# A change to a kernel

A Trainium2 kernel in raw Bass. Each change is traced through the code before it is run; then its result is given, and at the end why.

## The inputs

From the reference program:

~~~python
D_MODEL = 1024
BATCH = 1
SEQ = 256
DEPTH = 2
HEAD_DIM = 64
A_HEADS = 8
A_KV_HEADS = 2
A_WIDTH = A_HEADS * HEAD_DIM
A_KV_WIDTH = A_KV_HEADS * HEAD_DIM
IDX_HEADS = 4
IDX_DIM = 64
IDX_SCALE = (IDX_HEADS * IDX_DIM) ** -0.5
TOPK_MAX = 256
POOL_WINDOWS = (2, 4, 8, 16)
POOL_GROUP = 128
POOL_WIDTH = POOL_GROUP * len(POOL_WINDOWS)
EVEN_MIX_WIDTH = A_WIDTH + POOL_WIDTH
EVEN_IN_COLS = A_WIDTH + 2 * A_KV_WIDTH + IDX_HEADS * IDX_DIM + IDX_DIM + IDX_HEADS + POOL_WIDTH
C_HEADS = 16
C_WIDTH = C_HEADS * HEAD_DIM
D_FF = -(-8 * D_MODEL // (3 * 256)) * 256
N_EVEN = (DEPTH + 1) // 2
N_ODD = DEPTH // 2
Q_BLOCK = 128
EPS = 1e-6
DEPTH_2 = 1
RET_HEADS = 4
RET_DK = 128
RET_DV = 256
RET_CHUNK = 128
ROPE_BASE = 10000.0
MOBA_HEADS = 8
MOBA_DH = 64
MOBA_BLOCK = 256
MOBA_TOPK = 3
MOBA_QBLOCK = 64
FFN_HIDDEN = ((8 * D_MODEL + 3 * 256 - 1) // (3 * 256)) * 256
RET_QK = RET_HEADS * RET_DK
RET_V = RET_HEADS * RET_DV
MOBA_W = MOBA_HEADS * MOBA_DH
RMS_EPS = 1e-6
def setup_inputs(seed=0):
    out = dict(first_inputs(seed))
    for name, value in second_inputs(seed + 1).items():
        if name != "x":
            out[name + "_2"] = value
    return out
def setup_inputs(seed=0):
    import zlib
    import numpy as np
    out = dict(_drawn_inputs(seed))
    spreads = {}
    factors = {'ev_q_norm_g': 5.926,
     'ev_k_norm_g': 5.84,
     'norm1_w_2': 6.104,
     'q_norm_w_2': 8.0,
     'k_norm_w_2': 8.0,
     'norm2_w_2': 5.477}
    for name, (base, spread) in spreads.items():
        noise = np.random.default_rng([zlib.crc32(name.encode()), seed]).standard_normal(out[name].shape)
        drawn = base * np.exp(spread * noise) if base else spread * noise
        out[name] = __import__('jax').numpy.asarray(drawn.astype(out[name].dtype))
    for name, factor in factors.items():
        out[name] = (out[name] * factor).astype(out[name].dtype)
    return out
~~~

## The kernel

This version passes the check below. Parts that the changes do not touch are left out, as marked.

~~~python
from contextlib import ExitStack
import concourse.bass as bass
from concourse import mybir
import numpy as np
F32 = mybir.dt.float32
F32R = mybir.dt.float32r
ALU = mybir.AluOpType
ACT = mybir.ActivationFunctionType
AX_X = mybir.AxisListType.X
P = 128
SEQ = 256
NT = SEQ // P
D = 1024
KD = D // P
HD = 64
FF = 2816
FC = 256
FSTEPS = FF // FC
# ... lines 19 to 24 left out
RET_HEADS = 4
RET_DV = 256
RET_SCALE = 128 ** -0.5
MASKED = -(2.0 ** 100)
TAKEN = -(2.0 ** 127)
TRI = P + SEQ
UNIT = 2048
RING = 3
SETS = SET_A, SET_B, SET_C = (0, 1), (2, 3), (4, 5)
TALL_MID = (2, 3, 4, 5)
TALL_ENDS, TALL_SPLIT = (6, 7, 0, 1), (0, 1, 4, 5)
XT_BANKS = ((6, 7), (2, 3))
# ... lines 37 to 42 stand in the diff
                  ("rope", NT * 2 * P), ("bands", 4 * TRI), ("decay", RET_HEADS * TRI)):
    CONST_COLS[_name] = (_at, _n)
    _at += _n
CONST_N = _at
def constants():
    c = np.zeros((P, CONST_N), np.float32)
    def put(name, a):
        at, n = CONST_COLS[name]
# ... lines 51 to 59 left out
    src, dst = t[:, None], t[None, :]
# ... lines 61 to 77 left out
def program(nc, x, norm_mix_g, norm_ffn_g, ev_w_in, ev_w_out, ev_q_norm_g, ev_k_norm_g, ev_pool_w,
# ... lines 79 to 83 left out
    units = []
    def add_wide(w, c0, n=512):
        at = len(units)
        units.extend([wide_src(w, c0, n, 0), wide_src(w, c0, n, 4)])
        return at
    def add_tall(w, pairs):
        at = len(units)
        for p in pairs:
            units.append([(j, D, w[(2 * p + j) * P:(2 * p + j + 1) * P, :]) for j in range(2)])
# ... lines 93 to 99 stand in the diff
    U_KI = add_wide(w0, 1024, KI_COLS)
    U_KVQI = add_wide(w0, 512)
    U_POOL = add_wide(w0, 1024 + KI_COLS)
    U_Q = add_wide(w0, 0)
    U_EOUT = add_tall(ev_w_out[0], (2, 3, 0, 1))
    U_FFN = [add_ffn()]
# ... lines 106 to 112 left out
    U_MOBA = add_tall(w_moba_out_2[0], range(2))
    U_RET = add_tall(w_ret_out_2[0], range(4))
# ... lines 115 to 120 stand in the diff
    NORMS = [k for k in range(7) if NORM_G[k] is not None]
    FFN_NORM = (1, 3, 6)
    with ExitStack() as ctx:
        def sb(name, shape, dt=F32):
            return ctx.enter_context(nc.sbuf_tensor(name, shape, dt))
        def sem(name):
            return ctx.enter_context(nc.semaphore(name))
        raw = sb("raw", [P, RING, UNIT])
        high = sb("high", [P, RING, UNIT], F32R)
        low = sb("low", [P, RING, UNIT], F32R)
        xs = sb("xs", [P, NT, D])
        xn = sb("xn", [P, NT, D])
        xh = sb("xh", [P, KD, SEQ], F32R)
        xl = sb("xl", [P, KD, SEQ], F32R)
# ... lines 135 to 142 stand in the diff
        identr = sb("identr", [P, P], F32R)
        selbias = sb("selbias", [P, TRI], F32R)
        poolw = sb("poolw", [P, 4, P])
        small = sb("small", [P, 256])
        psum = ctx.enter_context(nc.psum_tensor("psum", [P, 8, 512], F32))
        def const(name):
            at, n = CONST_COLS[name]
            return cst[:, at:at + n]
        ident = const("ident")
# ... lines 152 to 177 left out
        def x_rstd(k, t):
            return rstd[:, 2 * k + t:2 * k + t + 1]
        class Carve:
            def __init__(self, at=0):
                self.at = at
            def __call__(self, n):
                self.at += n
                assert self.at <= 14 * 1024, self.at
                return arena[:, self.at - n:self.at]
        def blocks(ap, n):
# ... lines 188 to 193 stand in the diff
        e_sq = blocks(take(NT * 512), NT)
        e_kk = blocks(take(NT * P), NT)
        e_kw = take(SEQ)[0:KI_COLS, :]
# ... lines 197 to 209 left out
        take = Carve()
# ... lines 211 to 220 left out
        take = Carve(SOFTMAX_END)
# ... lines 222 to 243 left out
        first_half_in = [sem(f"first_half_in{i}") for i in range(2)]
        first_half_high, first_half_low = sem("first_half_high"), sem("first_half_low")
        small_in = sem("small_in")
        landed = [sem(f"landed{i}") for i in range(RING)]
        high_ready, low_ready, unit_used = sem("high_ready"), sem("low_ready"), sem("unit_used")
# ... lines 249 to 252 left out
        xn_ready, xT_ready, xh_ready, xl_ready = sem("xn_ready"), sem("xT_ready"), sem("xh_ready"), sem("xl_ready")
        x_added = sem("x_added")
        wide_ready = [sem("wide_ready_a"), sem("wide_ready_b"), sem("wide_ready_c")]
        tall_part = sem("tall_part")
        silu_ready, hidden_ready = sem("silu_ready"), sem("hidden_ready")
# ... lines 258 to 263 stand in the diff
        kiT_ready, qiT_ready, kiT_copied, qiT_copied = sem("kiT_ready"), sem("qiT_ready"), sem("kiT_copied"), sem("qiT_copied")
# ... lines 265 to 285 left out
        def bank(b, c0=0, c1=512):
            return psum[:, b, c0:c1]
# ... lines 288 to 295 left out
        def nth(k, t, q):
            return 4 * k + (t + 2 * q if k == 0 else 2 * t + q) + 1
        FIRST_ORDER = ((0, 0), (1, 0), (0, 1), (1, 1))
        HALVED = (U_KVQI, U_KVQI + 1)
# ... lines 300 to 315 left out
        def chunk_done(eng, unit, t):
            if t:
                eng.wait_ge(unit_used, unit + 2)
# ... lines 319 to 339 stand in the diff
        Z_BEFORE = {6 + p: (p, p + 1) for p in range(0, 8, 2)}
        WEIGHTS_AT = {6 + p: p for p in range(8)}
        A_T_BEFORE = {7 + p: p for p in range(8)}
        PV_MID = {10: (0, 1), 11: (2, 3), 12: (4, 5), 14: (6, 7)}
        A_T_BANK = 6
# ... lines 345 to 353 left out
        TOPK_SCORED = IDX_HEADS + 2 * ROUNDS + 1 + IDX_HEADS
# ... lines 355 to 391 stand in the diff
            def load_consts(first, last, done):
                c0, c1 = CONST_COLS[first][0], sum(CONST_COLS[last])
                sp.dma_start(cst[:, c0:c1], consts[:, c0:c1]).then_inc(done, 16)
# ... lines 395 to 403 left out
            n = early
# ... lines 405 to 411 stand in the diff
            for t in range(NT):
                for h in range(2):
                    sp.wait_ge(x_added, 4 * 5 + 2 * t + h + 1)
                    sp.dma_start(out[0, t * P:(t + 1) * P, h * 512:(h + 1) * 512], xs[:, t, h * 512:(h + 1) * 512]).then_inc(stored, 16)
            sp.wait_ge(stored, 16 * 2 * NT)
        @block.gpsimd
        def _(pool):
# ... lines 419 to 447 left out
            def split_low(n):
                pool.wait_ge(high_ready, n + 1)
                pool.wait_ge(low_ready, n)
                nc.gpsimd.tensor_tensor(low[:, n % RING, :], raw[:, n % RING, :], high[:, n % RING, :].bitcast(F32), ALU.subtract
                                        ).then_inc(low_ready, 1)
# ... lines 453 to 471 left out
            for t in range(NT):
                pool.wait_ge(gn_var_ready, t + 1)
                nc.gpsimd.tensor_scalar(gn_var[:, t, :], gn_mv[:, t, :, 1], 1.0, GN_EPS,
                                        ALU.mult, ALU.add).then_inc(gn_step, 1)
                pool.wait_ge(gn_step, t + 1)
                nc.gpsimd.tensor_tensor(gn_rstd[:, t, :], gn_var[:, t, :], neg_half[:, 0:RET_HEADS],
                                        ALU.pow).then_inc(gn_rstd_ready, 1)
# ... lines 479 to 493 stand in the diff
                if n >= RING:
                    act.wait_ge(unit_used, n - RING + 1)
                nc.scalar.activation(high[:, r, 0:UNIT // 2], raw[:, r, 0:UNIT // 2], ACT.Copy).then_inc(first_half_high, 1)
                act.wait_ge(landed[r], 32 * (n // RING + 1) - 16)
                nc.scalar.activation(high[:, r, UNIT // 2:], raw[:, r, UNIT // 2:], ACT.Copy).then_inc(high_ready, 1)
# ... lines 499 to 553 left out
            def softmax_out(a, j):
                act.wait_ge(pv_ready, 4 * a + j + 1)
                nc.scalar.activation(blocks(mh[:, j, :], NT), pv_out(a, j, slice(None)), ACT.Copy).then_inc(pv_high, 1)
# ... lines 557 to 559 left out
            def pair_T(a, j):
                for e in range(2):
# ... lines 562 to 594 stand in the diff
                if q:
                    split_high(t)
                act.wait_ge(xT_ready, nth(0, t, q))
                nc.scalar.activation(xh[:, 4 * q:4 * q + 4, t * P:(t + 1) * P],
                                     bank(XT_BANKS[t][q]).rearrange("p (k n) -> p k n", k=4), ACT.Copy).then_inc(xh_ready, 1)
# ... lines 600 to 774 left out
            for n in range(U_WO, U_FFN[2]):
                split_high(n + 2)
            x_high(6, 5)
            split_high(U_FFN[2] + 2)
# ... lines 779 to 791 stand in the diff
                nc.vector.tensor_tensor(low[:, r, 0:UNIT // 2], raw[:, r, 0:UNIT // 2], high[:, r, 0:UNIT // 2].bitcast(F32),
                                        ALU.subtract).then_inc(first_half_low, 1)
                dve.wait_ge(high_ready, n + 1)
                nc.vector.tensor_tensor(low[:, r, UNIT // 2:], raw[:, r, UNIT // 2:], high[:, r, UNIT // 2:].bitcast(F32),
                                        ALU.subtract).then_inc(low_ready, 1)
# ... lines 797 to 821 left out
            def residual(unit, end, banks):
                def add(t, h):
                    tall_done(unit, end, t, h)
                    nc.vector.tensor_tensor(xs[:, t, half(h)], bank(banks[2 * t + h]), xs[:, t, half(h)], ALU.add
                                            ).then_inc(x_added, 1)
                return add
# ... lines 828 to 874 left out
            def softmax_out(a, j):
                dve.wait_ge(pv_high, 4 * a + j + 1)
                nc.vector.tensor_tensor(blocks(ml[:, j, :], NT), pv_out(a, j, slice(None)), blocks(mh[:, j, :].bitcast(F32), NT),
                                        ALU.subtract).then_inc(pv_low, 1)
# ... lines 879 to 881 left out
            def pair_norm(a, j):
                for e in range(2):
# ... lines 884 to 918 stand in the diff
                first_gained(t, q)
# ... lines 920 to 944 left out
            def step(ins):
                nonlocal steps
                steps += 1
                ins.then_inc(topk_step, 1)
                dve.wait_ge(topk_step, steps)
# ... lines 950 to 1144 left out
            add = ffn(2)
# ... lines 1146 to 1149 left out
        def _(pe):
            def three_products(out, n, k, cols, sh, sl, c0, c1, start, stop):
                wh, wl = slot_tile(high, n, k, cols)[:, c0:c1], slot_tile(low, n, k, cols)[:, c0:c1]
                nc.tensor.matmul(out, sh, wh, start=start, stop=False, skip_group_check=True)
                nc.tensor.matmul(out, sh, wl, start=False, stop=False, skip_group_check=True)
# ... lines 1155 to 1169 stand in the diff
                        kk = 4 * second + k
                        if halved and t == 0 and k == 2:
                            pe.wait_ge(low_ready, n + 1)
                        s = (slice(None), kk, slice(t * P, (t + 1) * P))
                        ins = three_products(bank(banks[t], 0, cols), n, k, cols, xh[s], xl[s], 0, cols,
                                             kk == 0, kk == KD - 1)
                    if second and t == 0:
                        ins.then_inc(done, 1)
                    if mid and t == 0:
                        mid()
                ins.then_inc(unit_used, 1)
            def wide(unit, second, cols=512, xk=None, mid=None):
                s = chunk_set(unit)
                wide_unit(unit + second, second, SETS[s], cols, wide_ready[s], xk=xk, mid=mid,
                          free=() if second else reads_before(unit))
            def tall_quarter(n, k0, t, k, start):
                s = (slice(None), k0 + k, slice(t * P, (t + 1) * P))
# ... lines 1187 to 1194 stand in the diff
                        wait_x(xk, t, k0 // 4)
                    for k, h in order:
                        s = (slice(None), k0 + k, slice(t * P, (t + 1) * P))
                        ins = three_products(bank(banks[2 * t + h]), n, k, D, sh[s], sl[s], h * 512, (h + 1) * 512,
                                             start and k == 0, stop and k == 1)
                        if stop and k == 1 and (t, h) != (1, 1):
                            ins.then_inc(tall_part, 1)
                            if late and (t, h) == (1, 0):
                                late()
                    if mid and t == 0:
                        mid()
                ins.then_inc(unit_used, 1)
            def transposes(dst_bank, srcs, done):
                for j, src in enumerate(srcs):
                    ins = nc.tensor.transpose(bank(dst_bank, j * P, (j + 1) * P), src, ident)
                ins.then_inc(done, 1)
# ... lines 1211 to 1214 left out
            XT_LATE, XT_BEFORE, XT_MID = ((0, 0), (0, 1)), ((1, 0),), ((1, 1),)
# ... lines 1216 to 1233 left out
            def softmax_pv(a, j, v):
                pe.wait_ge(probsT_copied, 8 * a + 2 * j + 2)
                for q, b, i in ((0, 0, 0), (1, 0, 1), (1, 1, 2)):
                    for e in range(2):
                        dst = pv_out(a, j, slice(e * HD, (e + 1) * HD))[:, q, :]
                        ins = nc.tensor.matmul(dst, v(b, e), probsT_of(a, j)[:, e, i * P:(i + 1) * P], start=i < 2, stop=i != 1,
                                               skip_group_check=True)
                ins.then_inc(pv_ready, 1)
# ... lines 1242 to 1270 stand in the diff
            for q in range(2):
                nc.tensor.matmul(bank(FIRST_GAIN_BANKS[q]), ones, gains[:, q * 512:(q + 1) * 512], start=True, stop=True
# ... lines 1273 to 1275 left out
            def index_unit(second):
# ... lines 1277 to 1279 left out
                dst = psum[0:KI_COLS, KW_BANK, 0:SEQ]
# ... lines 1281 to 1563 left out
~~~

## The check

Each version is built for the chip and then run in the instruction-level simulator with its race detector on. The run must end, and the outputs must be finite and agree with the reference within bounds. A version can fail by a data race, a semaphore race, a deadlock, NaN or inf, wrong values, a read of memory that it has not written, or a refusal by the build. The simulator fills memory that was never written with NaN and refuses most reads of bytes that still belong to an earlier tile.

## Change 1, to the kernel above

~~~diff
--- before.py
+++ after.py
@@ -37,6 +37,22 @@
 E_LB, M_LB = (0, 1), ((4, 5), (6, 7))
 KW_BANK, KW_T_BANK = 4, 5
 PT_BANK = 6
+PAIRS = (2, 5, 8)
+PLAIN = (0, 1, 4, 7, 10)
+def downs_within(p):
+    return (0, 1) if p == PAIRS[0] else (p - 2, p - 1, p - 3)
+def ffn_order():
+    order = [("U", 0, 0), ("U", 0, 1), ("U", 1, 0), ("U", 1, 1)]
+    for p in PAIRS:
+        w = [("D", c) for c in downs_within(p)]
+        order += [("P", p, 1), w[0], ("P", p, 5), w[1], ("P", p, 6)] + w[2:] + [("P", p, 2), ("P", p, 3)]
+        order += [("U", p + 2, 0), ("P", p, 7), ("U", p + 2, 1), ("P", p, 4)]
+    return order + [("D", c) for c in downs_within(FSTEPS)]
+FFN_ORDER = ffn_order()
+FFN_UNITS = len(FFN_ORDER)
+FFN_AT = {name: i for i, name in enumerate(FFN_ORDER)}
+DOWNS = [name[1] for name in FFN_ORDER if name[0] == "D"]
+DOWN_SEQ = {c: i for i, c in enumerate(DOWNS)}
 CONST_COLS = {}
 _at = 0
 for _name, _n in (("ident", P), ("causal", TRI), ("hold", TRI), ("keep", P),
@@ -93,7 +109,7 @@
         return at
     def add_ffn():
         at = len(units)
-        units.extend([None] * (3 * FSTEPS))
+        units.extend([None] * FFN_UNITS)
         return at
     w0 = ev_w_in[0]
     KI_COLS = HD + IDX_HEADS
@@ -115,6 +131,8 @@
     U_WO = add_tall(w_o_2[0], range(4))
     U_FFN.append(add_ffn())
     N_UNITS = len(units)
+    RING_UNITS = [n for n in range(N_UNITS) if not any(0 <= n - u < FFN_UNITS and FFN_ORDER[n - u][0] == "P" for u in U_FFN)]
+    RING_AT = {n: m for m, n in enumerate(RING_UNITS)}
     FFN_W = [(ffn_w1[0], ffn_w3[0], ffn_w2[0]), (ffn_w1[1], ffn_w3[1], ffn_w2[1]),
              (w_ffn_gate_2[0], w_ffn_up_2[0], w_ffn_down_2[0])]
     NORM_G = [norm_mix_g[0], norm_ffn_g[0], norm_mix_g[1], norm_ffn_g[1], norm1_w_2[0], None, norm2_w_2[0]]
@@ -135,8 +153,8 @@
         mh = sb("mh", [P, KD, SEQ], F32R)
         ml = sb("ml", [P, KD, SEQ], F32R)
         gains = sb("gains", [P, D])
-        gh = sb("gh", [P, 2, SEQ], F32R)
-        gl = sb("gl", [P, 2, SEQ], F32R)
+        gh = sb("gh", [P, 2, 2, SEQ], F32R)
+        gl = sb("gl", [P, 2, 2, SEQ], F32R)
         arena = sb("arena", [P, 14 * 1024])
         DECAY_AT = CONST_COLS["decay"][0]
         cst = sb("cst", [P, DECAY_AT])
@@ -188,6 +206,13 @@
             return ap.rearrange("p (t n) -> p t n", t=n)
         take = Carve()
         f_silu, f_hidden = blocks(take(NT * FC), NT), blocks(take(NT * FC), NT)
+        X11, X12, X22, X21, XT1, XT2 = (take(UNIT) for _ in range(6))
+        f_s1 = take(512)
+        f_diag = blocks(take(NT * P), NT)
+        f_ones = take(P)
+        f_x = XT1.rearrange("p (k n) -> p k n", k=KD)
+        f_sums = XT2.rearrange("p (s k n) -> p s k n", s=4, k=4)
+        f_C12, f_C22, f_C21, f_half = xn[:, 0, 0:512], xn[:, 0, 512:1024], xn[:, 1, 0:512], xn[:, 1, 512:512 + FC]
         take = Carve()
         probs, probsT = blocks(take(2 * TRI), 2), blocks(take(2 * TRI), 2)
         SOFTMAX_END = take.at
@@ -258,6 +283,12 @@
         hiddenT_ready, gh_ready, gl_ready = sem("hiddenT_ready"), sem("gh_ready"), sem("gl_ready")
         head_sq, head_sum, head_ms_ready = sem("head_sq"), sem("head_sum"), sem("head_ms_ready")
         head_rs_ready, head_normed = sem("head_rs_ready"), sem("head_normed")
+        x11_in, x12_in, x22_in, x21_in = sem("x11_in"), sem("x12_in"), sem("x22_in"), sem("x21_in")
+        t_ready, prep_step, rbc_ready = sem("t_ready"), sem("prep_step"), sem("rbc_ready")
+        sums_high, sums_low = sem("sums_high"), sem("sums_low")
+        s1_ready, s5_ready, u2_ready, u3_ready = sem("s1_ready"), sem("s5_ready"), sem("u2_ready"), sem("u3_ready")
+        c12_ready, c22_ready, c21_ready = sem("c12_ready"), sem("c22_ready"), sem("c21_ready")
+        pair_silu, pair_hidden = sem("pair_silu"), sem("pair_hidden")
         headT_ready, headT_copied = sem("headT_ready"), sem("headT_copied")
         kw_copied, kw_ready = sem("kw_copied"), sem("kw_ready")
         ki_copied, vqi_copied, idx_w_copied = sem("ki_copied"), sem("vqi_copied"), sem("idx_w_copied")
@@ -319,21 +350,30 @@
             else:
                 s = chunk_set(unit)
                 before = sum(1 for u, ss, _ in wide_chunks if ss == s and u < unit)
-                steps = (FSTEPS - 1) * sum(1 for u in U_FFN if u < unit) if s == 0 else 0
+                steps = (len(PLAIN) - 1) * sum(1 for u in U_FFN if u < unit) if s == 0 else 0
                 eng.wait_ge(wide_ready[s], before + steps + 1)
         def step_done(eng, f, c, t):
             if t:
-                eng.wait_ge(unit_used, U_FFN[f] + (3 * c + 1 if c_late(c) else 2))
+                eng.wait_ge(unit_used, U_FFN[f] + FFN_AT["U", c, 1] + 1)
             else:
                 ss = step_set(c)
                 before = sum(1 for u, s, _ in wide_chunks if s == ss and u < U_FFN[f])
-                eng.wait_ge(wide_ready[ss], before + ((FSTEPS - 1) * f + c if c_late(c) else f + 1))
+                eng.wait_ge(wide_ready[ss], before + ((len(PLAIN) - 1) * f + PLAIN.index(c) if c else f + 1))
         def step_set(c):
-            return 0 if c_late(c) else 2
-        def hidden_tile(first, last, c):
-            return last[:, 0:2, :] if isinstance(c, int) and c == FSTEPS - 1 else first[:]
-        def c_late(c):
-            return not isinstance(c, int) or c > 0
+            return 0 if c else 2
+        def plain_seq(f, c):
+            return len(PLAIN) * f + PLAIN.index(c)
+        def down_seq(f, c):
+            return FSTEPS * f + DOWN_SEQ[c]
+        def pair_seq(f, p):
+            return len(PAIRS) * f + PAIRS.index(p)
+        def hidden_of(c):
+            if c in PLAIN:
+                return f_hidden[:, 0, :], f_hidden[:, 1, :]
+            return (f_half, f_C21[:, 0:FC]) if c in PAIRS else (f_C12[:, 0:FC], f_C22[:, 0:FC])
+        def landed_count(n):
+            m = RING_AT[n]
+            return 32 * (m // RING + 1) - 16 * sum(1 for u in HALVED if u <= n and u % RING == m % RING)
         QK_T_BEFORE = {3: (0, 0), 5: (0, 1)}
         QK_T_MID = {7: (1, 0), 9: (1, 1)}
         QK_T_BANK = {(0, 0): 4, (0, 1): 6, (1, 0): 6, (1, 1): 6}
@@ -355,37 +395,65 @@
         block = ctx.enter_context(nc.Block())
         @block.sync
         def _(sp):
+            def ring_slot_free(n):
+                m = RING_AT[n]
+                if m >= RING:
+                    sp.wait_ge(low_ready, RING_UNITS[m - RING] + 1)
+                return m % RING
             def load(n):
-                if n >= RING:
-                    sp.wait_ge(low_ready, n - RING + 1)
+                r = ring_slot_free(n)
                 for k0, cols, src in units[n]:
                     rows = src.shape[0] // P
-                    dst = raw[:, n % RING, k0 * cols:(k0 + rows) * cols].rearrange("p (k c) -> p k c", k=rows)
-                    done = first_half_in[HALVED.index(n)] if n in HALVED and k0 == 0 else landed[n % RING]
+                    dst = raw[:, r, k0 * cols:(k0 + rows) * cols].rearrange("p (k c) -> p k c", k=rows)
+                    done = first_half_in[HALVED.index(n)] if n in HALVED and k0 == 0 else landed[r]
                     sp.dma_start(dst, src.rearrange("(k p) c -> p k c", p=P)).then_inc(done, 16)
-            def load_up(f, n, c, k0, after):
-                sp.wait_ge(low_ready, after)
-                dst = raw[:, n % RING, :].rearrange("p (k c) -> p k c", k=4)
+            def up_quarter(f, dst, c, second, done):
+                dst = dst.rearrange("p (k c) -> p k c", k=4)
                 for j in range(2):
-                    src = FFN_W[f][j][k0 * P:(k0 + 4) * P, bass.ds(c * FC, FC)]
-                    sp.dma_start(dst[:, :, j * FC:(j + 1) * FC], src.rearrange("(k p) c -> p k c", p=P)
-                                 ).then_inc(landed[n % RING], 16)
-            def load_down(f, n, c, after):
-                sp.wait_ge(low_ready, after)
+                    src = FFN_W[f][j][second * 4 * P:(second + 1) * 4 * P, c * FC:(c + 1) * FC]
+                    sp.dma_start(dst[:, :, j * FC:(j + 1) * FC], src.rearrange("(k p) c -> p k c", p=P)).then_inc(done, 16)
+            def load_up(f, c, second):
+                r = ring_slot_free(U_FFN[f] + FFN_AT["U", c, second])
+                up_quarter(f, raw[:, r, :], c, second, landed[r])
+            def load_down(f, c):
+                r = ring_slot_free(U_FFN[f] + FFN_AT["D", c])
                 for j in range(2):
-                    sp.dma_start(raw[:, n % RING, j * D:(j + 1) * D], FFN_W[f][2][bass.ds(c * FC + j * P, P), :]
-                                 ).then_inc(landed[n % RING], 16)
+                    sp.dma_start(raw[:, r, j * D:(j + 1) * D], FFN_W[f][2][c * FC + j * P:c * FC + (j + 1) * P, :]
+                                 ).then_inc(landed[r], 16)
             def load_ffn(f):
                 n0 = U_FFN[f]
-                load_up(f, n0, 0, 0, n0 - RING + 1)
-                load_up(f, n0 + 1, 0, 4, n0 + 1 - RING + 1)
-                n = n0 + 2
-                with sp.Fori(0, FSTEPS - 1) as i:
-                    load_up(f, n, i + 1, 0, n - RING + 1 + 3 * i)
-                    load_up(f, n + 1, i + 1, 4, n + 1 - RING + 1 + 3 * i)
-                    load_down(f, n + 2, i, n + 2 - RING + 1 + 3 * i)
-                n = n0 + 3 * FSTEPS - 1
-                load_down(f, n, FSTEPS - 1, n - RING + 1)
+                p = PAIRS[0]
+                load_up(f, 0, 0)
+                load_up(f, 0, 1)
+                load_up(f, 1, 0)
+                load_up(f, 1, 1)
+                sp.wait_ge(low_ready, ARENA_FREE[f])
+                up_quarter(f, X11, p, 0, x11_in)
+                up_quarter(f, X12, p + 1, 0, x12_in)
+                load_down(f, 0)
+                up_quarter(f, X22, p + 1, 1, x22_in)
+                up_quarter(f, X21, p, 1, x21_in)
+                load_down(f, 1)
+                for p in PAIRS:
+                    def after_low(i):
+                        sp.wait_ge(low_ready, n0 + FFN_AT["P", p, i] + 1)
+                    last = p == PAIRS[-1]
+                    load_up(f, p + 2, 0)
+                    if not last:
+                        after_low(5)
+                        up_quarter(f, X11, p + 3, 0, x11_in)
+                    load_up(f, p + 2, 1)
+                    load_down(f, p + 1)
+                    if not last:
+                        after_low(3)
+                        up_quarter(f, X22, p + 4, 1, x22_in)
+                        up_quarter(f, X21, p + 3, 1, x21_in)
+                    load_down(f, p + 2)
+                    if not last:
+                        after_low(7)
+                        up_quarter(f, X12, p + 4, 0, x12_in)
+                    load_down(f, p)
+            ARENA_FREE = (U_EOUT + 5, U_FFN[1] + 1, U_WO + 3)
             for t, q in FIRST_ORDER:
                 sp.dma_start(xs[:, t, q * 512:(q + 1) * 512], x[0, t * P:(t + 1) * P, q * 512:(q + 1) * 512]
                              ).then_inc(x_in[t][q], 16)
@@ -405,7 +473,7 @@
             while n < N_UNITS:
                 if n in U_FFN:
                     load_ffn(U_FFN.index(n))
-                    n += 3 * FSTEPS
+                    n += FFN_UNITS
                 else:
                     load(n)
                     n += 1
@@ -479,15 +547,18 @@
             row_rstd(6, 5)
         @block.scalar
         def _(act):
-            def split_high(n, i=0):
-                if isinstance(i, int) and n + 3 * i >= N_UNITS:
+            def split_high(n):
+                if n >= N_UNITS:
                     return
-                cols = sum(s.shape[0] // P * c for _, c, s in units[n]) if n < N_UNITS and units[n] else UNIT
-                act.wait_ge(landed[n % RING], 32 * (n // RING + 1) + 32 * i - 16 * sum(1 for u in HALVED if u <= n and u % RING == n % RING))
+                r = RING_AT[n] % RING
+                cols = sum(s.shape[0] // P * c for _, c, s in units[n]) if units[n] else UNIT
+                act.wait_ge(landed[r], landed_count(n))
                 if n >= RING:
-                    act.wait_ge(unit_used, n - RING + 1 + 3 * i)
-                nc.scalar.activation(high[:, n % RING, 0:cols], raw[:, n % RING, 0:cols], ACT.Copy
-                                     ).then_inc(high_ready, 1)
+                    act.wait_ge(unit_used, n - RING + 1)
+                nc.scalar.activation(high[:, n % RING, 0:cols], raw[:, r, 0:cols], ACT.Copy).then_inc(high_ready, 1)
+            def block_high(n, src):
+                act.wait_ge(unit_used, n - RING + 1)
+                nc.scalar.activation(high[:, n % RING, :], src, ACT.Copy).then_inc(high_ready, 1)
             def split_high_halves(n):
                 i, r = HALVED.index(n), n % RING
                 act.wait_ge(first_half_in[i], 16)
@@ -562,33 +633,92 @@
                     softmax_T(a, 2 * j + e)
             def ffn(f):
                 n0 = U_FFN[f]
+                r0, r1 = x_rstd(FFN_NORM[f], 0), x_rstd(FFN_NORM[f], 1)
                 def gated(c):
                     for t in range(NT):
                         step_done(act, f, c, t)
-                        if f or c_late(c):
-                            act.wait_ge(hidden_ready, 2 * (FSTEPS * f + c) - 1 + t)
+                        if plain_seq(f, c):
+                            act.wait_ge(hidden_ready, 2 * plain_seq(f, c) - 1 + t)
                         nc.scalar.activation(f_silu[:, t, :], bank(SETS[step_set(c)][t], 0, FC), ACT.Silu,
                                              scale=x_rstd(FFN_NORM[f], t)).then_inc(silu_ready, 1)
                 def hiddenT(c):
-                    act.wait_ge(hiddenT_ready, FSTEPS * f + c + 1)
-                    if (f or c_late(c)) and not (isinstance(c, int) and c == FSTEPS - 1):
-                        act.wait_ge(unit_used, n0 + 2 + 3 * c)
-                    nc.scalar.activation(hidden_tile(gh, mh, c), bank(6).rearrange("p (k n) -> p k n", k=2), ACT.Copy).then_inc(gh_ready, 1)
-                def step(c, i):
-                    split_high(n0 + 4, i)
-                    split_high(n0 + 5, i)
-                    hiddenT(c - 1)
-                    gated(c)
-                    split_high(n0 + 6, i)
-                split_high(n0 + 3)
+                    s = DOWN_SEQ[c]
+                    act.wait_ge(hiddenT_ready, down_seq(f, c) + 1)
+                    if s >= 2:
+                        act.wait_ge(unit_used, n0 + FFN_AT["D", DOWNS[s - 2]] + 1)
+                    nc.scalar.activation(gh[:, s % 2], bank(6).rearrange("p (k n) -> p k n", k=2), ACT.Copy).then_inc(gh_ready, 1)
+                def up(c, second):
+                    split_high(n0 + FFN_AT["U", c, second])
+                def down(c):
+                    split_high(n0 + FFN_AT["D", c])
+                def pair_product_done(p, i):
+                    act.wait_ge(unit_used, n0 + FFN_AT["P", p, i] + 1)
+                def high_b11(p):
+                    act.wait_ge(x11_in, 32 * pair_seq(f, p) + 32)
+                    block_high(n0 + FFN_AT["P", p, 1], X11)
+                def high_b21(p):
+                    act.wait_ge(x21_in, 32 * pair_seq(f, p) + 32)
+                    block_high(n0 + FFN_AT["P", p, 2], X21)
+                def high_b22(p):
+                    act.wait_ge(x22_in, 32 * pair_seq(f, p) + 32)
+                    block_high(n0 + FFN_AT["P", p, 3], X22)
+                def high_t(p, j):
+                    act.wait_ge(t_ready, 4 * pair_seq(f, p) + j)
+                    block_high(n0 + FFN_AT["P", p, (5, 6, 7, 4)[j - 1]], (XT1, XT2, X12, XT2)[j - 1])
+                def pair(p):
+                    g = pair_seq(f, p)
+                    w = downs_within(p)
+                    pair_product_done(p, 1)
+                    nc.scalar.activation(f_s1, bank(0), ACT.Copy, scale=r0).then_inc(s1_ready, 1)
+                    hiddenT(w[1])
+                    high_t(p, 1)
+                    down(w[1])
+                    high_t(p, 2)
+                    pair_product_done(p, 5)
+                    nc.scalar.activation(f_C22, bank(1), ACT.Copy).then_inc(s5_ready, 1)
+                    if p > PAIRS[0]:
+                        hiddenT(w[2])
+                        down(w[2])
+                    high_b21(p)
+                    high_b22(p)
+                    up(p + 2, 0)
+                    pair_product_done(p, 2)
+                    nc.scalar.activation(f_half, bank(0, 0, FC), ACT.Silu, scale=r0).then_inc(pair_silu, 1)
+                    high_t(p, 3)
+                    act.wait_ge(c12_ready, g + 1)
+                    nc.scalar.activation(f_C12[:, 0:FC], f_C12[:, 0:FC], ACT.Silu).then_inc(pair_silu, 1)
+                    up(p + 2, 1)
+                    high_t(p, 4)
+                    act.wait_ge(c22_ready, g + 1)
+                    nc.scalar.activation(f_C22[:, 0:FC], f_C22[:, 0:FC], ACT.Silu).then_inc(pair_silu, 1)
+                    if p < PAIRS[-1]:
+                        high_b11(p + 3)
+                    else:
+                        down(p + 1)
+                    gated(p + 2)
+                    hiddenT(p + 1)
+                    if p < PAIRS[-1]:
+                        down(p + 1)
+                    else:
+                        down(p + 2)
+                    act.wait_ge(c21_ready, g + 1)
+                    nc.scalar.activation(f_C21[:, 0:FC], f_C21[:, 0:FC], ACT.Silu).then_inc(pair_silu, 1)
+                up(1, 1)
                 act.wait_ge(rstd_ready, 2 * NORMS.index(FFN_NORM[f]) + 2)
                 gated(0)
-                step(1, 0)
-                with act.Fori(1, FSTEPS - 2) as i:
-                    step(i + 1, i)
-                step(FSTEPS - 1, FSTEPS - 2)
-                hiddenT(FSTEPS - 1)
-                split_high(n0 + 3 * FSTEPS + 1)
+                high_b11(PAIRS[0])
+                hiddenT(0)
+                act.wait_ge(prep_step, 9 * f + 9)
+                nc.scalar.activation(mh[:].rearrange("p k n -> p (k n)"), XT2, ACT.Copy).then_inc(sums_high, 1)
+                down(0)
+                gated(1)
+                for p in PAIRS:
+                    pair(p)
+                hiddenT(10)
+                down(8)
+                hiddenT(8)
+                split_high(n0 + FFN_UNITS)
+                split_high(n0 + FFN_UNITS + 1)
             act.dma_start(gains[P - 1:P, :], NORM_G[0].rearrange("(o n) -> o n", o=1)).then_inc(first_gain_in, 16)
             act.dma_start(ident, consts[:, 0:P]).then_inc(ident_in, 16)
             for t, q in FIRST_ORDER:
@@ -779,13 +909,17 @@
             ffn(2)
         @block.vector
         def _(dve):
-            def split_low(n, i=0):
-                if isinstance(i, int) and n + 3 * i >= N_UNITS:
+            def split_low(n):
+                if n >= N_UNITS:
                     return
-                cols = sum(s.shape[0] // P * c for _, c, s in units[n]) if n < N_UNITS and units[n] else UNIT
-                dve.wait_ge(high_ready, n + 1 + 3 * i)
-                nc.vector.tensor_tensor(low[:, n % RING, 0:cols], raw[:, n % RING, 0:cols],
+                cols = sum(s.shape[0] // P * c for _, c, s in units[n]) if units[n] else UNIT
+                dve.wait_ge(high_ready, n + 1)
+                nc.vector.tensor_tensor(low[:, n % RING, 0:cols], raw[:, RING_AT[n] % RING, 0:cols],
                                         high[:, n % RING, 0:cols].bitcast(F32), ALU.subtract).then_inc(low_ready, 1)
+            def block_low(n, src):
+                dve.wait_ge(high_ready, n + 1)
+                nc.vector.tensor_tensor(low[:, n % RING, :], src, high[:, n % RING, :].bitcast(F32), ALU.subtract
+                                        ).then_inc(low_ready, 1)
             def split_low_halves(n):
                 i, r = HALVED.index(n), n % RING
                 dve.wait_ge(first_half_high, i + 1)
@@ -884,35 +1018,136 @@
                     softmax_norm(a, 2 * j + e)
             def ffn(f):
                 n0 = U_FFN[f]
+                r0, r1 = x_rstd(FFN_NORM[f], 0), x_rstd(FFN_NORM[f], 1)
                 def gated(c):
                     for t in range(NT):
-                        dve.wait_ge(silu_ready, 2 * (FSTEPS * f + c) + t + 1)
-                        if f or c_late(c):
-                            dve.wait_ge(hiddenT_ready, FSTEPS * f + c)
+                        dve.wait_ge(silu_ready, 2 * plain_seq(f, c) + t + 1)
+                        if c:
+                            dve.wait_ge(hiddenT_ready, down_seq(f, PLAIN[PLAIN.index(c) - 1]) + 1)
                         nc.vector.scalar_tensor_tensor(out=f_hidden[:, t, :], in0=bank(SETS[step_set(c)][t], FC, 2 * FC),
                                                        scalar=x_rstd(FFN_NORM[f], t), in1=f_silu[:, t, :],
                                                        op0=ALU.mult, op1=ALU.mult).then_inc(hidden_ready, 1)
                 def hiddenT(c):
-                    dve.wait_ge(gh_ready, FSTEPS * f + c + 1)
-                    nc.vector.tensor_tensor(hidden_tile(gl, ml, c), bank(6).rearrange("p (k n) -> p k n", k=2),
-                                            hidden_tile(gh, mh, c).bitcast(F32),
+                    b = DOWN_SEQ[c] % 2
+                    dve.wait_ge(gh_ready, down_seq(f, c) + 1)
+                    nc.vector.tensor_tensor(gl[:, b], bank(6).rearrange("p (k n) -> p k n", k=2), gh[:, b].bitcast(F32),
                                             ALU.subtract).then_inc(gl_ready, 1)
-                def step(c, i):
-                    split_low(n0 + 4, i)
-                    split_low(n0 + 5, i)
-                    hiddenT(c - 1)
-                    gated(c)
-                    if isinstance(c, int) and c == FSTEPS - 1:
-                        hiddenT(c)
-                    split_low(n0 + 6, i)
-                split_low(n0 + 3)
+                def up(c, second):
+                    split_low(n0 + FFN_AT["U", c, second])
+                def down(c):
+                    split_low(n0 + FFN_AT["D", c])
+                def low_of(p, i):
+                    src = {1: X11, 2: X21, 3: X22, 4: XT2, 5: XT1, 6: XT2, 7: X12}[i]
+                    block_low(n0 + FFN_AT["P", p, i], src)
+                def pair_product_done(p, i):
+                    dve.wait_ge(unit_used, n0 + FFN_AT["P", p, i] + 1)
+                def t1(p):
+                    dve.wait_ge(x11_in, 32 * pair_seq(f, p) + 32)
+                    dve.wait_ge(x12_in, 32 * pair_seq(f, p) + 32)
+                    nc.vector.tensor_tensor(XT1, X12, X11, ALU.subtract).then_inc(t_ready, 1)
+                def t2(p):
+                    dve.wait_ge(x22_in, 32 * pair_seq(f, p) + 32)
+                    dve.wait_ge(t_ready, 4 * pair_seq(f, p) + 1)
+                    nc.vector.tensor_tensor(XT2, X22, XT1, ALU.subtract).then_inc(t_ready, 1)
+                def t3(p):
+                    nc.vector.tensor_tensor(X12, X22, X12, ALU.subtract).then_inc(t_ready, 1)
+                def t4(p):
+                    dve.wait_ge(x21_in, 32 * pair_seq(f, p) + 32)
+                    dve.wait_ge(t_ready, 4 * pair_seq(f, p) + 2)
+                    nc.vector.tensor_tensor(XT2, X21, XT2, ALU.subtract).then_inc(t_ready, 1)
+                def x_sums():
+                    at = 9 * f
+                    dve.wait_ge(rbc_ready, f + 1)
+                    dve.wait_ge(prep_step, at + 4)
+                    nc.vector.tensor_tensor(f_x, f_x, bank(7, 0, SEQ).unsqueeze(1).to_broadcast([P, KD, SEQ]), ALU.mult
+                                            ).then_inc(prep_step, 1)
+                    a11, a12, a21, a22 = (f_x[:, 4 * q:4 * q + 4, t * P:(t + 1) * P] for t in range(NT) for q in range(2))
+                    s1, s2, s3, s4 = (f_sums[:, i] for i in range(4))
+                    dve.wait_ge(prep_step, at + 5)
+                    nc.vector.tensor_tensor(s1, a21, a22, ALU.add).then_inc(prep_step, 1)
+                    nc.vector.tensor_tensor(s3, a11, a21, ALU.subtract).then_inc(prep_step, 1)
+                    dve.wait_ge(prep_step, at + 6)
+                    nc.vector.tensor_tensor(s2, s1, a11, ALU.subtract).then_inc(prep_step, 1)
+                    dve.wait_ge(prep_step, at + 8)
+                    nc.vector.tensor_tensor(s4, a12, s2, ALU.subtract).then_inc(prep_step, 1)
+                def pair(p):
+                    g = pair_seq(f, p)
+                    w = downs_within(p)
+                    low_of(p, 5)
+                    hiddenT(w[1])
+                    t2(p)
+                    down(w[1])
+                    low_of(p, 6)
+                    if p > PAIRS[0]:
+                        hiddenT(w[2])
+                        down(w[2])
+                    low_of(p, 2)
+                    t3(p)
+                    pair_product_done(p, 6)
+                    dve.wait_ge(s1_ready, g + 1)
+                    nc.vector.tensor_tensor(f_C12, bank(7), f_s1, ALU.add).then_inc(u2_ready, 1)
+                    t4(p)
+                    low_of(p, 3)
+                    up(p + 2, 0)
+                    dve.wait_ge(pair_silu, 4 * g + 1)
+                    nc.vector.scalar_tensor_tensor(out=f_half, in0=bank(0, FC, 2 * FC), scalar=r0, in1=f_half,
+                                                   op0=ALU.mult, op1=ALU.mult).then_inc(pair_hidden, 1)
+                    low_of(p, 7)
+                    pair_product_done(p, 3)
+                    dve.wait_ge(u2_ready, g + 1)
+                    nc.vector.tensor_tensor(f_C12, bank(1), f_C12, ALU.add).then_inc(c12_ready, 1)
+                    up(p + 2, 1)
+                    dve.wait_ge(pair_silu, 4 * g + 2)
+                    nc.vector.tensor_tensor(f_C12[:, 0:FC], f_C12[:, FC:], f_C12[:, 0:FC], ALU.mult).then_inc(pair_hidden, 1)
+                    if p < PAIRS[-1]:
+                        t1(p + 3)
+                    pair_product_done(p, 7)
+                    nc.vector.tensor_tensor(f_C21, bank(7), f_s1, ALU.add).then_inc(u3_ready, 1)
+                    dve.wait_ge(u3_ready, g + 1)
+                    dve.wait_ge(s5_ready, g + 1)
+                    nc.vector.tensor_tensor(f_C22, f_C21, f_C22, ALU.add).then_inc(c22_ready, 1)
+                    low_of(p, 4)
+                    dve.wait_ge(pair_silu, 4 * g + 3)
+                    nc.vector.tensor_tensor(f_C22[:, 0:FC], f_C22[:, FC:], f_C22[:, 0:FC], ALU.mult).then_inc(pair_hidden, 1)
+                    if p < PAIRS[-1]:
+                        low_of(p + 3, 1)
+                    else:
+                        down(p + 1)
+                    gated(p + 2)
+                    hiddenT(p + 1)
+                    if p < PAIRS[-1]:
+                        down(p + 1)
+                    else:
+                        down(p + 2)
+                    pair_product_done(p, 4)
+                    nc.vector.scalar_tensor_tensor(out=f_C21, in0=bank(7), scalar=r1, in1=f_C21, op0=ALU.mult, op1=ALU.add
+                                                   ).then_inc(c21_ready, 1)
+                    dve.wait_ge(pair_silu, 4 * g + 4)
+                    nc.vector.tensor_tensor(f_C21[:, 0:FC], f_C21[:, FC:], f_C21[:, 0:FC], ALU.mult).then_inc(pair_hidden, 1)
+                up(1, 1)
                 dve.wait_ge(rstd_ready, 2 * NORMS.index(FFN_NORM[f]) + 2)
+                nc.vector.memset(f_ones, 1.0).then_inc(prep_step, 1)
+                for t in range(NT):
+                    nc.vector.tensor_scalar(f_diag[:, t, :], ident, x_rstd(FFN_NORM[f], t), None, ALU.mult).then_inc(prep_step, 1)
+                dve.wait_ge(xl_ready, nth(FFN_NORM[f], 1, 1))
+                nc.vector.tensor_tensor(f_x, xh[:].bitcast(F32), xl[:].bitcast(F32), ALU.add).then_inc(prep_step, 1)
                 gated(0)
-                step(1, 0)
-                with dve.Fori(1, FSTEPS - 2) as i:
-                    step(i + 1, i)
-                step(FSTEPS - 1, FSTEPS - 2)
-                return residual(n0, n0 + 3 * FSTEPS, TALL_MID)
+                low_of(PAIRS[0], 1)
+                hiddenT(0)
+                x_sums()
+                down(0)
+                dve.wait_ge(sums_high, f + 1)
+                nc.vector.tensor_tensor(ml[:].rearrange("p k n -> p (k n)"), XT2, mh[:].bitcast(F32).rearrange("p k n -> p (k n)"),
+                                        ALU.subtract).then_inc(sums_low, 1)
+                t1(PAIRS[0])
+                gated(1)
+                for p in PAIRS:
+                    pair(p)
+                hiddenT(10)
+                down(8)
+                hiddenT(8)
+                split_low(n0 + FFN_UNITS)
+                return residual(n0, n0 + FFN_UNITS, TALL_MID)
             nc.vector.memset(gains[0:P - 1, :], 0.0).then_inc(zeros_ready, 1)
             first_gained = gained(0, 0)
             for t, q in FIRST_ORDER:
@@ -1155,15 +1390,17 @@
                 return nc.tensor.matmul(out, sl, wh, start=False, stop=stop, skip_group_check=True)
             def wait_x(k, t, q):
                 pe.wait_ge(xl_ready, nth(k, t, q))
-            def wide_unit(n, second, banks, cols, done, i=0, xk=None, mid=None, free=()):
-                halved = isinstance(i, int) and n + 3 * i in HALVED
+            def wide_unit(n, second, banks, cols, done, xk=None, mid=None, free=(), bank_free=None):
+                halved = n in HALVED
                 if halved:
                     pe.wait_ge(first_half_low, HALVED.index(n) + 1)
                 else:
-                    pe.wait_ge(low_ready, n + 1 + 3 * i)
+                    pe.wait_ge(low_ready, n + 1)
                 for t in range(NT):
                     for q, v in free:
                         pe.wait_ge(q, v - 1 + t)
+                    if bank_free is not None:
+                        pe.wait_ge(*bank_free[t])
                     if xk is not None:
                         wait_x(xk, t, second)
                     for k in range(4):
@@ -1187,8 +1424,8 @@
                 for h in range(2):
                     ins = three_products(bank(TALL_MID[2 * t + h]), n, k, D, mh[s], ml[s], h * 512, (h + 1) * 512, start and k == 0, False)
                 return ins
-            def tall_unit(n, sh, sl, k0, banks, start, stop, i=0, mid=None, xk=None, late=None):
-                pe.wait_ge(low_ready, n + 1 + 3 * i)
+            def tall_unit(n, sh, sl, k0, banks, start, stop, mid=None, xk=None, late=None):
+                pe.wait_ge(low_ready, n + 1)
                 order = [(k, h) for h in range(2) for k in range(2)] if stop else [(k, h) for k in range(2) for h in range(2)]
                 for t in range(NT):
                     if xk is not None:
@@ -1242,29 +1479,85 @@
             def ffn(f, xk, late=None):
                 n0 = U_FFN[f]
                 def hiddenT(c):
-                    pe.wait_ge(hidden_ready, 2 * (FSTEPS * f + c) + 2)
-                    if f or c_late(c):
-                        pe.wait_ge(gl_ready, FSTEPS * f + c)
-                    transposes(6, [f_hidden[:, t, k * P:(k + 1) * P] for k in range(2) for t in range(NT)], hiddenT_ready)
-                def down(n, c, start, stop, i=0, mid=None, late=None):
-                    pe.wait_ge(gl_ready, FSTEPS * f + c + 1)
-                    tall_unit(n, hidden_tile(gh, mh, c), hidden_tile(gl, ml, c), 0, TALL_MID, start, stop, i, mid, late=late)
-                def step(c, i, start, mid=None):
-                    n = n0 + 2
-                    if not (isinstance(c, int) and c == 1):
-                        pe.wait_ge(hidden_ready, 2 * (FSTEPS * f + c))
-                    wide_unit(n, 0, SET_A, 512, wide_ready[0], i)
-                    hiddenT(c - 1)
-                    wide_unit(n + 1, 1, SET_A, 512, wide_ready[0], i)
-                    down(n + 2, c - 1, start, False, i, mid)
+                    if c in PLAIN:
+                        pe.wait_ge(hidden_ready, 2 * plain_seq(f, c) + 2)
+                    elif c in PAIRS:
+                        pe.wait_ge(pair_hidden, 4 * pair_seq(f, c) + 4)
+                    else:
+                        pe.wait_ge(pair_hidden, 4 * pair_seq(f, c - 1) + 3)
+                    if down_seq(f, c):
+                        pe.wait_ge(gl_ready, down_seq(f, c))
+                    rows = hidden_of(c)
+                    transposes(6, [rows[t][:, k * P:(k + 1) * P] for k in range(2) for t in range(NT)], hiddenT_ready)
+                def down(c, late=None):
+                    s = DOWN_SEQ[c]
+                    pe.wait_ge(gl_ready, down_seq(f, c) + 1)
+                    tall_unit(n0 + FFN_AT["D", c], gh[:, s % 2], gl[:, s % 2], 0, TALL_MID, s == 0, s == FSTEPS - 1, late=late)
+                def product(p, i, out, tile, start, stop):
+                    n = n0 + FFN_AT["P", p, i]
+                    pe.wait_ge(low_ready, n + 1)
+                    for k in range(4):
+                        ins = three_products(out, n, k, 512, *tile(k), 0, 512, start and k == 0, stop and k == 3)
+                    ins.then_inc(unit_used, 1)
+                def x_tile(t, q):
+                    def tile(k):
+                        s = (slice(None), 4 * q + k, slice(t * P, (t + 1) * P))
+                        return xh[s], xl[s]
+                    return tile
+                def sum_tile(i):
+                    def tile(k):
+                        s = (slice(None), 2 * (i - 1) + k // 2, slice(k % 2 * P, (k % 2 + 1) * P))
+                        return mh[s], ml[s]
+                    return tile
+                def x_row_scales():
+                    pe.wait_ge(prep_step, 9 * f + 3)
+                    for t in range(NT):
+                        ins = nc.tensor.matmul(bank(7, t * P, (t + 1) * P), f_ones, f_diag[:, t, :], start=True, stop=True,
+                                               skip_group_check=True)
+                    ins.then_inc(rbc_ready, 1)
+                def pair(p):
+                    g = pair_seq(f, p)
+                    w = downs_within(p)
+                    pe.wait_ge(hidden_ready, 2 * plain_seq(f, p - 1) + 1)
+                    product(p, 1, bank(0), x_tile(0, 0), True, False)
+                    hiddenT(w[1])
+                    down(w[0])
+                    pe.wait_ge(sums_low, f + 1)
+                    product(p, 5, bank(1), sum_tile(1), True, False)
+                    if p > PAIRS[0]:
+                        hiddenT(w[2])
+                    down(w[1])
+                    if p > PAIRS[0]:
+                        pe.wait_ge(c21_ready, g)
+                    product(p, 6, bank(7), sum_tile(2), True, False)
+                    if p > PAIRS[0]:
+                        down(w[2])
+                    pe.wait_ge(s1_ready, g + 1)
+                    product(p, 2, bank(0), x_tile(0, 1), False, True)
+                    pe.wait_ge(s5_ready, g + 1)
+                    product(p, 3, bank(1), sum_tile(4), False, True)
+                    wide_unit(n0 + FFN_AT["U", p + 2, 0], 0, SET_A, 512, wide_ready[0],
+                              bank_free=((pair_hidden, 4 * g + 1), (c12_ready, g + 1)))
+                    pe.wait_ge(u2_ready, g + 1)
+                    product(p, 7, bank(7), sum_tile(3), False, True)
+                    wide_unit(n0 + FFN_AT["U", p + 2, 1], 1, SET_A, 512, wide_ready[0])
+                    hiddenT(p + 1)
+                    pe.wait_ge(u3_ready, g + 1)
+                    product(p, 4, bank(7), x_tile(1, 1), True, True)
                 xT(xk, XT_BEFORE)
                 wide_unit(n0, 0, SET_C, 512, wide_ready[2], xk=xk, mid=lambda: xT(xk, XT_MID))
                 wide_unit(n0 + 1, 1, SET_C, 512, wide_ready[2], xk=xk)
-                step(1, 0, True)
-                with pe.Fori(1, FSTEPS - 2) as i:
-                    step(i + 1, i, False)
-                step(FSTEPS - 1, FSTEPS - 2, False, mid=lambda: hiddenT(FSTEPS - 1))
-                down(n0 + 3 * FSTEPS - 1, FSTEPS - 1, False, True, late=late)
+                x_row_scales()
+                wide_unit(n0 + 2, 0, SET_A, 512, wide_ready[0])
+                hiddenT(0)
+                wide_unit(n0 + 3, 1, SET_A, 512, wide_ready[0])
+                for p in PAIRS:
+                    pair(p)
+                hiddenT(10)
+                down(9)
+                hiddenT(8)
+                down(10)
+                down(8, late)
             pe.wait_ge(first_gain_in, 16)
             pe.wait_ge(ones_ready, 1)
             pe.wait_ge(zeros_ready, 1)
~~~

### Trace

1. Hunks in order.
- FFN order tables: PAIRS, PLAIN, DOWNS, FFN_AT.
- add_ffn now reserves FFN_UNITS; RING_AT separates the raw slot from the unit number.
- gh and gl get a second buffer.
- Arena carve: X11, X12, X22, X21, XT1, XT2, f_s1, f_diag, f_ones. xn is reused for f_C12, f_C22, f_C21, f_half.
- New semaphores.
- step_done, sequence helpers and landed_count.
- SP loads into the ring and the X blocks.
- ACT: split_high, block_high, new ffn.
- DVE: split_low, block_low, t1..t4, x_sums, pair.
- PE: wide_unit loses i and gains bank_free; tall_unit loses i; product and pair are new, on banks 0, 1, 7.

2. Unit table. FFN_ORDER gives U00=0, U01=1, U10=2, U11=3, P1=4, D0=5, P5=6, D1=7, P6=8, P2=9, P3=10, U40=11, P7=12, U41=13, P4=14. For p=5: P1=15, D3=16, P5=17, D4=18, P6=19, D2=20, P2=21, P3=22, U70=23 and so on to P4=26. For p=8: 27..38, then D9=39, D10=40, D8=41. That is 42 units, 21 in the ring. Both are multiples of 3, so outside the FFN `RING_AT[n] % RING == n % RING`, and pool's unchanged `raw[:, n % RING, :]` still names the right slot.

3. Does each engine issue units in numeric order, as cumulative waits need? ACT: 3, b11=4, down(0)=5; pair(2): 6, 7, 8, 9, 10, 11, 12, 13, 14, then high_b11(5)=15, down(3)=16. pair(5): 17, 18, 19, down(2)=20, 21.. . The last pair: down(9)=39, down(10)=40, then down(8)=41. DVE has the same list. PE runs 4, 5, 6, 7, 8, 9 and so on. SP's ring loads go U, U, U, U, D0, D1, U40, U41, D3, D4, D2, matching RING_UNITS. All agree.

4. Algebra. T1=B12-B11, T2=B22-T1, T3=B22-B12, and XT2 = B21-T2, that is -T4. S1..S4 are a21+a22, S1-a11, a11-a21, a12-S2. Bank 0: P1+P2 = C11. Bank 1: P5, then +P3; with U2=P6+P1 this gives C12. Bank 7: P6+P7, plus f_s1 gives U3; U3+P5 is C22; U3 + r1·(A22·(-T4)) is C21. P1 is unscaled and `scale=r0` turns it into f_s1; P4 is unscaled and gets r1; the sums carry rstd through f_x. C11 gets r0 at the silu and the product. The scales are consistent. sum_tile's (2(i-1)+k//2)·256+(k%2)·128 equals i-1 times 512 plus 128k, the f_sums layout.

5. Space. Arena: 1024+12288+512+256+128 = 14208 ≤ 14336. SBUF bytes per partition: rings 73728, xs/xn/xh/xl 32768, mh/ml 16384, gains 4096, gh/gl 8192, arena 57344, cst 3072·4=12288, identr/selbias/poolw/small 5120. The sum is 209920, against about 208 KiB. It fits by about 2,900 unless a left-out line allocates more.

6. PSUM banks. P1 into bank 0 waits `hidden_ready 2*plain_seq+1`, after DVE read t=0 there. P5 into bank 1 follows hiddenT(w[1]), which waits for both halves. ACT reads bank 0, then `s1_ready` before P2; ACT reads bank 1, then `s5_ready` before P3. bank_free (pair_hidden 4g+1, c12_ready g+1) guards the wide unit per bank. Bank 7: u2_ready before P7, u3_ready before P4, c21_ready g before the next P6; for the first pair `sums_low` follows DVE's read of the rstd broadcast. Start flags: P1, P5, P6 and P4 start, P2, P3 and P7 accumulate, and nothing else enters those banks between. x_row_scales' second start clears only bits in bank 7, leaving data. No collision appears.

7. X block reuse. X11 is reloaded after low of P5, which on DVE follows t1 and low P1. X22 and X21 are reloaded after low P3; t3, t4 and low P2 precede it. X12 is reloaded after low P7, its last reader. t4 overwrites XT2 after low_of(6), which waited for ACT's high of P6. t1(p+3) overwrites XT1 after low P5. RAW on DVE: t2 waits t_ready 4g+1, t4 waits 4g+2. t3's X12 reaches ACT by 4g+3, and low_of(7) by high_ready.

8. prep_step: memset and two diags 3, f_x 4, scaled 5, s1 6, s3 7, s2 8, s4 9. s2 waits 6, s4 waits 8, ACT waits 9, PE waits 3. Exact. rbc_ready f+1 is posted once per FFN. The 2048-wide copy fills mh, earlier read by tall units that the residual and norm already ordered.

9. Deadlock, pair(2) by hand: ACT n=8 needs D0 used is not required (unit_used ≥ 6, P1 and D0: n=5 must be used). PE down(0) needs low 5 and gl_ready 1, both before. n=9 needs P5 used, n=10 needs D1, n=11 needs P6. P6 needs low 8 only. n=12 needs P2, which needs s1_ready; n=13 needs P3; n=14 needs U40, which needs pair_hidden 4g+1 and c12_ready, both earlier on DVE. DVE's t1(5) needs x12_in: SP first loads D4 (low of 11) and waits low 12, both before t1. n=15 needs P7, n=16 needs U41. PE's P4 needs low 14, already issued. The opening phrase of this step is corrected: n=8 does require D0 used, and it is.

10. Middle trip, pair(5): hiddenT(2) on PE waits pair_hidden 4, posted at the end of DVE's pair(2) after ACT's fourth silu; gl_ready 4 comes from hiddenT(4). gh[s%2] with s=4 waits for DOWNS[2]=3 used. Next D2 waits low 20, issued. Last trip: no t1 or b11; down(9), down(10) replace them. SP's D8 waits low of U10,1 (37). Progress continues to `down(8, late)`, start at s=0 and stop at s=10.

11. Counts: wide_ready[0] gains 4 per FFN, and step_done uses index 1..4 plus 4f. pair_silu and pair_hidden post half, C12, C22, C21; hiddenT(p+1) waits 4g+3, hiddenT(p) 4g+4. x*_in waits at multiples of 32, each pair of DMAs issued only after the previous wait was passed, so the half-landed case the Trainium skill's DMA page describes is avoided.

12. xn reuse. PE's transposes of xn end within the first wide unit, and the first f_C write follows P5. After the FFN, xn is rewritten after x_added, which follows PE's hiddenT(8). The late transposes into bank 7 follow pair_hidden 4g+4, itself after c21_ready.

13. Arena prefetch before the earlier phase ends? X11 is loaded after load_up(1,1), whose ring wait already demands low of n0, plus ARENA_FREE. Whether attention's arena readers are done when DVE issues low of n0 for f=0 and f=1 depends on left-out lines. For f=2, `for n in range(U_WO, U_FFN[2]): split_high(n + 2)` puts it inside the output projection, past the softmaxes. This stays the open risk.

14. Operands: each DVE instruction has at most one PSUM tensor input; f_ones and f_diag are both fp32 into matmul; pool gets no PSUM. Legal as far as the printed lines go.

15. Weighing: orders, counts, banks and algebra close. The riskiest new access is the DMA into X11/X12 in the arena, covered by `sp.wait_ge(low_ready, ARENA_FREE[f])`, with its deciding neighbours unseen. A pass is forecast; if it fails, a race on the arena is likeliest.

Verdict before the run: it passes the check (chance of passing: 77 in 100).

### Result

The version passed the check.

## Why change 1 passed

A near version failed with a data race:

~~~text
RaceCondition: Single-core race (core 0)
READ(arena) without proper synchronization with prior op WRITE(arena) that updates x11_in to 48, but this READ only waited on x11_in >= 32. The prior op is SDMA packets on HWDGE queue of SP (qSPDynamicHW) engines 0,1,2,3,4,5,6,7,8,9,10,11,12,13,14,15 (#51 on engine 0).
Prior Instruction I-120 :  SP DMACopy wait:S[low_ready]>=17 out=[dt.float32@arena_set+1024:[[14336, 128], [512, 4], [1, 256]]] in=[dt.float32@in_ffn_w1_set+1280:[[2816, 128], [360448, 4], [1, 256]]] queue=qSPDynamicHW mode=Copy oob_is_err=True cce_op=AluOpType.bypass single_packet=False ant_dge_precooked=True  update:S[x11_in]+=16
[cut]
~~~

From that version to this one:

~~~diff
--- before.py
+++ after.py
@@ -439,8 +439,8 @@
                         sp.wait_ge(low_ready, n0 + FFN_AT["P", p, i] + 1)
                     last = p == PAIRS[-1]
+                    load_up(f, p + 2, 0)
                     if not last:
-                        after_low(1)
+                        after_low(5)
                         up_quarter(f, X11, p + 3, 0, x11_in)
-                    load_up(f, p + 2, 0)
                     load_up(f, p + 2, 1)
                     load_down(f, p + 1)
~~~

X11 has three readers in pair 2: ACT's high copy, DVE's low of P1, and DVE's `t1(PAIRS[0])`. The prologue issues `low_of(PAIRS[0], 1)` first and `t1` only after `hiddenT(0)`, `x_sums()` and `down(0)`. So low of P1 does not show that `t1` has read X11. The refill of X11 therefore waits `after_low(5)`: low of P5 is issued in `pair(2)`, behind `t1` on the in-order Vector queue, and it reads XT1, which `t1` writes.

The near version waited `after_low(1)`. With n0 = 12, that is 12 + 4 + 1 = 17, the message's `low_ready>=17`. The write goes to X11 (arena + 1024) and raises x11_in to 48, while a READ had waited only for 32. The message does not print the reader; it is likely `t1`. The present wait is 12 + 6 + 1 = 19.

In later pairs `t1(p + 3)` precedes `low_of(p + 3, 1)`, so only the first refill of each FFN was exposed. The moved `load_up(f, p + 2, 0)` waits only for low of U(1,1), count 16, and so does not supply this order. The deciding rule comes from the code and the message: a DMA refill must be ordered after every reader of the old bytes. The pass is the simulator's; no chip run is shown.

The trace in hindsight. The forecast was right. Step 7 decided it: X11 is reloaded after low of P5, which follows `t1` and low P1. Step 11 rests on the same order. Step 9's opening words "is not required" about D0 were corrected inside the step.

Steps 5, 12 and 13 leaned on left-out lines: other allocations, xn's later writers, and the earlier arena readers. The pass settles these for the simulator. Step 15 ranked the `ARENA_FREE` wait as riskiest, while the near version broke at the X11 refill that step 7 had closed.

To carry over. When a DMA refills a buffer behind a count posted by one of its readers, list all readers and check the first trip separately: a prologue may issue them in another order than the loop does.
